# A change to a kernel

A Trainium2 kernel in raw Bass. Each change is traced through the code before it is run; then its result is given, and at the end why.

## The inputs

From the reference program:

~~~python
D_MODEL = 1024
BATCH = 1
SEQ = 512
DEPTH = 2
CTX_LEN = 256
GRID_W = 64
HEAD_DIM = 64
GLA_HEADS = 4
GLA_DK = 32
GLA_DV = 64
GLA_RANK = 16
GLA_TAU = 16.0
GLA_CHUNK = 64
NAT_HEADS = 4
NAT_WIN_ROWS = 8
NAT_WIN_COLS = 16
SWA_Q_HEADS = 8
SWA_KV_HEADS = 2
SWA_WINDOW = 128
SWA_BLOCK = SWA_WINDOW
ROPE_BASE = 10000.0
N_EXPERTS = 16
EXPERT_FF = 1024
CAPACITY_FACTOR = 2
NORM_EPS = 1e-6
GLA_WIDTH = GLA_HEADS * GLA_DV
NAT_WIDTH = NAT_HEADS * HEAD_DIM
SWA_WIDTH = SWA_Q_HEADS * HEAD_DIM
MIX_WIDTH = GLA_WIDTH + NAT_WIDTH + SWA_WIDTH
KV_WIDTHS = (GLA_HEADS * GLA_DK, GLA_WIDTH, GLA_RANK, GLA_RANK, NAT_WIDTH, NAT_WIDTH, SWA_KV_HEADS * HEAD_DIM, SWA_KV_HEADS * HEAD_DIM)
Q_WIDTHS = (GLA_HEADS * GLA_DK, GLA_WIDTH, NAT_WIDTH, SWA_WIDTH)
KV_WIDTH = sum(KV_WIDTHS)
IN_WIDTH = KV_WIDTH + sum(Q_WIDTHS)
kernel_name = 'hybrid_dit_gla_natten_swa_ecmoe'
_drawn_inputs = setup_inputs
def setup_inputs(seed: int = 0) -> dict:
    key = jax.random.key(seed)
    ks = jax.random.split(key, 18)
    def nrm(k, shape, scale):
        return jax.random.normal(k, shape, jnp.float32) * scale
    return {
        'x': nrm(ks[0], (BATCH, SEQ, D_MODEL), 1.0),
        'c': nrm(ks[1], (BATCH, D_MODEL), 1.0),
        'ctx': nrm(ks[2], (BATCH, CTX_LEN, D_MODEL), 1.0),
        'c_ctx': nrm(ks[3], (D_MODEL,), 1.0),
        'w_mod': nrm(ks[4], (DEPTH, D_MODEL, 6 * D_MODEL), 0.5 * D_MODEL ** -0.5),
        'b_mod': nrm(ks[5], (DEPTH, 6 * D_MODEL), 0.02),
        'norm_gains': 1.0 + nrm(ks[6], (DEPTH, 4, D_MODEL), 0.05),
        'w_in': nrm(ks[7], (DEPTH, D_MODEL, IN_WIDTH), D_MODEL ** -0.5),
        'w_out': nrm(ks[8], (DEPTH, MIX_WIDTH, D_MODEL), MIX_WIDTH ** -0.5),
        'gla_a_up': nrm(ks[9], (DEPTH, 2, GLA_RANK, GLA_HEADS * GLA_DK), GLA_RANK ** -0.5),
        'gla_a_bias': 1.0 + nrm(ks[10], (DEPTH, 2, GLA_HEADS * GLA_DK), 0.5),
        'gla_norm': 1.0 + nrm(ks[11], (DEPTH, GLA_DV), 0.05),
        'nat_rpb': nrm(ks[12], (DEPTH, NAT_HEADS, 2 * NAT_WIN_ROWS - 1, 2 * NAT_WIN_COLS - 1), 0.02),
        'swa_sink': nrm(ks[13], (DEPTH, SWA_Q_HEADS), 0.5),
        'w_router': nrm(ks[14], (DEPTH, D_MODEL, N_EXPERTS), D_MODEL ** -0.5),
        'w_gate': nrm(ks[15], (DEPTH, N_EXPERTS, D_MODEL, EXPERT_FF), D_MODEL ** -0.5),
        'w_up': nrm(ks[16], (DEPTH, N_EXPERTS, D_MODEL, EXPERT_FF), D_MODEL ** -0.5),
        'w_down': nrm(ks[17], (DEPTH, N_EXPERTS, EXPERT_FF, D_MODEL), EXPERT_FF ** -0.5),
    }
def setup_inputs(seed=0):
    import zlib
    import numpy as np
    out = dict(_drawn_inputs(seed))
    spreads = {}
    factors = {'nat_rpb': 8.0, 'swa_sink': 8.0}
    for name, (base, spread) in spreads.items():
        noise = np.random.default_rng([zlib.crc32(name.encode()), seed]).standard_normal(out[name].shape)
        drawn = base * np.exp(spread * noise) if base else spread * noise
        out[name] = __import__('jax').numpy.asarray(drawn.astype(out[name].dtype))
    for name, factor in factors.items():
        out[name] = (out[name] * factor).astype(out[name].dtype)
    return out
~~~

## The kernel

This version passes the check below. Parts that the changes do not touch are left out, as marked.

~~~python
import concourse.bass as bass
from concourse import mybir
from contextlib import ExitStack
P = 128
D = 1024
KC = D // P
LAT, CTX = 512, 256
TOK = LAT + CTX
NLT, NCT = LAT // P, CTX // P
NT = NLT + NCT
DEPTH = 2
GRID_W = 64
# ... lines 13 to 70 left out
GK, GQ, NQ, NK, SK, SQ, AL = 0, 1, 2, 4, 6, 7, 11
# ... lines 72 to 74 left out
C_ID, C_MF, C_MB, C_COS, C_SIN, C_ROT, C_HM, C_SUM = 0, 128, 256, 384, 896, 1408, 1536, 1540
# ... lines 76 to 79 left out
PER = {"z": 2, "z_out": 2, "softplus": 2, "scan": 12, "totc": 2, "ke_arg": 2, "ke_exp": 2, "ke": 2,
       "tot_exp": 1, "keT": 3, "keT_out": 1, "dSm": 10, "dS": 5, "state": 10, "rope": 5, "rot": 5,
       "q_arg": 6, "q_exp": 6, "qk": 6, "gla_ms": 1, "gla_rms": 1, "gate_silu": 1, "gate_gain": 1 + NT,
       "gla_o": 1, "router_in": 1, "router_parts": 2, "router_sb": 2,
       "logits": 1, "logit_sub": 1, "logit_exp": 1, "aff": 1, "affT": 1, "picked": 1, "vals": 1, "pickedT": 2, "ptok": 1, "comb": 1 + NLT, "acc": NCT + 1,
       "proj": 2 * NT + 29, "proj_out": 2 * NT + 29, "scores": NT, "masked": NT, "A": NT, "o": NT, "o_out": NT,
# ... lines 86 to 100 left out
def before(name, l, half):
    return sum(PASSES[name][:2 * l + (half == "f")])
def bass_hybrid_dit(nc, x_all, cvec, consts, band_d, iotarow_d, params_d, nat_bias, wstream, xkeep, xn_lat, xn_ctx, acc_lat, acc_ctx, out):
# ... lines 104 to 108 left out
    V, S, T = nc.vector, nc.scalar, nc.tensor
    ctx = ExitStack()
    with ctx:
        def sb(name, n, dt=f32):
            return ctx.enter_context(nc.sbuf_tensor(name, [P, n], dt))
# ... lines 114 to 126 left out
        ps = ctx.enter_context(nc.psum_tensor("ps", [P, 8 * 512], f32))
        def bank(b, n=512, at=0):
            return ps[:, b * 512 + at:b * 512 + at + n]
        def v3(ap, a):
            return ap.rearrange("p (a b) -> p a b", a=a)
        ident = cst[:, C_ID:C_ID + P]
        X = v3(big[:, 0:NT * D], NT)
        GROW = v3(big[:, NT * D:NT * D + 2 * D], 2)
        XN = v3(big[:, 8 * D:8 * D + NT * D], NT)
        FM = v3(big[:, 0:NFM * TOK], NFM)
# ... lines 137 to 139 left out
        ACC = v3(hT[:, :], NT)
# ... lines 141 to 145 left out
        rs = small[:, 16:16 + 12]
# ... lines 147 to 158 left out
        KW = 5 * P
        BIAS = [w(3 * NAT_KEYS * i, 3 * NAT_KEYS) for i in range(2)]
        PR = [w(1536 + KW * i, KW) for i in range(6)]
        PTP = [v3(w(1536 + 6 * KW + 2 * KW * i, 2 * KW), 2) for i in range(2)]
# ... lines 163 to 182 left out
        PT_L, PT_C = [take(512) for _ in range(2)], [take(256) for _ in range(2)]
# ... lines 184 to 191 left out
        YL = [take(512) for _ in range(2)]
# ... lines 193 to 196 left out
        SQUARES, GAIN_X = w(tokens_at, D), w(tokens_at + D, D)
        GROW_F = [w(picked_at + D, D), w(picked_at, D)]
# ... lines 199 to 214 left out
        X_CTX = v3(hT[:, 0:NCT * D], NCT)
        NORM = [big[:, NT * D + t * P:NT * D + (t + 1) * P] for t in range(NLT)] + [hT[:, (NCT * KC + c) * P:(NCT * KC + c + 1) * P] for c in range(NCT)]
        sems = {}
        def sem(name):
            if name not in sems:
                sems[name] = ctx.enter_context(nc.semaphore(name))
            return sems[name]
# ... lines 222 to 252 left out
        def tiles(l):
            return [4, 5, 0, 1, 2, 3] if l < DEPTH - 1 else [0, 1, 2, 3]
# ... lines 255 to 288 left out
        def in_layer(l, p):
            return 0 <= p < pairs(l)
        def is_lat(l, p):
            return in_layer(l, p) and kind_of(l, p)[3] > 0
        def is_mid(l, p):
            return in_layer(l, p) and kind_of(l, p)[3] == 3 * P
        def lat_upto(l, p):
            return sum(is_lat(k, q) for k in range(l + 1) for q in range(pairs(k) if k < l else p + 1))
        def mid_upto(l, p):
            return sum(is_mid(k, q) for k in range(l + 1) for q in range(pairs(k) if k < l else p + 1))
        def head_scores(p, nl):
            s0 = 1536 * (p % 2)
            if not nl:
                return ps[:, s0:s0 + 1024].rearrange("p (j c) -> p j c", j=2)[:, :, 0:CTX]
            a = s0 + 384 - nl
            return ps[:, a:a + 2 * (512 + nl)].rearrange("p (j c) -> p j c", j=2)[:, :, 0:nl + CTX]
# ... lines 305 to 310 left out
        T4, T5, PV, RT = bank(6), v3(bank(7, 256), 2), bank(7, P, 256), bank(7, P, 384)
        def stats(p):
            at_ = 8960 + 16 * (p % 4)
            return {n: w(at_ + 2 * i, 2) for i, n in enumerate(("max", "neg", "sum", "sink", "den", "recip"))}
        STEPS = NT - 1
        F_ORD, B_ORD = [4, 5, 0, 1, 2, 3], [5, 4, 3, 2, 1, 0]
        ZERO_DMAS = 16 * NT
        C_ZERO, ONES_SET = 1, 2
        SUMMED = [NLT, NLT + 1, 1]
# ... lines 320 to 325 stand in the diff
            return 32 * i + 32 * PAIRS * l
        def mod_steps(l, units_done):
            return (2 * KC * units_done) if l == 0 else 2 * KC * len(MOD_DVE[0]) + KC * units_done
        def mod_vectors(l, r):
# ... lines 330 to 337 left out
        def _(sp):
# ... lines 339 to 341 left out
            def used(n):
# ... lines 343 to 345 left out
                elif kind == "m":
                    sp.wait_ge(sem("modrow"), mod_place(k))
                elif kind == "out":
                    sp.wait_ge(sem("wo"), len(tiles(l)) + l * PER["wo"])
# ... lines 350 to 353 left out
            for t in range(NT):
                sp.dma_start(X[:, t, :], x_all[t * P:(t + 1) * P, :]).then_inc(sem(f"x_in{t}"), 16)
# ... lines 356 to 361 left out
            for l in range(DEPTH):
                for j in range(SLOTS):
                    if j < RING:
                        used(last_in(l, turned(l, j)))
                    elif j == SLOTS - 2:
# ... lines 367 to 399 left out
            for t in range(NLT):
                sp.wait_ge(sem("x_ready"), t + 1 + (DEPTH - 1) * NLT)
                sp.dma_start(out[t * P:(t + 1) * P, :], X[:, t, :]).then_inc(sem("stored"), 16)
            sp.wait_ge(sem("stored"), 16 * NLT)
        @block.gpsimd
        def _(pool):
# ... lines 406 to 416 left out
            for l in range(DEPTH):
                us = units(l)
                if l:
                    for t in range(NLT):
                        pool.wait_ge(sem("x_ready"), t + 1)
                        pool.dma_start(xkeep[t * P:(t + 1) * P, :], X[:, t, :]).then_inc(sem("x_saved"), 16)
# ... lines 423 to 443 left out
                pool.memset(BAND[:, 3 * P:3 * P + CTX], 0.0).then_inc(sem("pool_set"), 1)
# ... lines 445 to 453 left out
                for q in range(pairs(l)):
                    pool.wait_ge(sem("recip"), q + 1 + l * PER["recip"])
                    if q >= 2:
                        pool.wait_ge(sem("pv"), q - 1 + l * PER["pv"])
# ... lines 458 to 467 left out
                pool.wait_ge(sem("pv"), pairs(l) + l * PER["pv"])
                for t in tiles(l):
                    src = x_all if l == 0 else xkeep
                    pool.dma_start(X[:, t, :], src[t * P:(t + 1) * P, :]).then_inc(sem(f"x_rows{t}"), 16)
                for i, t in enumerate(tiles(l)):
                    pool.wait_ge(sem("x_mid"), i + 1 + l * PER["x_mid"])
                    pool.wait_ge(sem("xn"), i + 1 + before("xn", l, "f"))
                    pool.dma_start(xkeep[t * P:(t + 1) * P, :], X[:, t, :]).then_inc(sem("x_saved"), 16)
# ... lines 476 to 491 left out
                pool.wait_ge(sem("xn_saved"), 16 * (len(tiles(l)) + l * NT))
# ... lines 493 to 495 left out
                def scatter_add(n):
                    pool.wait_ge(sem("yev"), n + 1)
                    pool.wait_ge(sem("added"), ZERO_DMAS + 32 * n)
                    pool.indirect_dma_start(acc_lat, bass.IndirectOffsetOnAxis(ap=add_l[:, n:n + 1], axis=0), YL[n % 2], None,
                                            compute_op=ALU.add).then_inc(sem("added"), 16)
                    pool.indirect_dma_start(acc_ctx, bass.IndirectOffsetOnAxis(ap=add_c[:, n:n + 1], axis=0), YC[n % 2][:, 0:D // 4], None,
                                            compute_op=ALU.add).then_inc(sem("added"), 16)
                def x_again():
# ... lines 504 to 509 left out
                    for t in range(NLT):
                        pool.dma_start(X[:, t, :], xkeep[t * P:(t + 1) * P, :]).then_inc(sem(f"x_rows{t}"), 16)
                if ctx_too:
# ... lines 513 to 526 left out
                    for t in tiles(l):
                        if t < NLT:
                            src = acc_lat[2 * P * t:2 * P * (t + 1), :].rearrange("(p h) c -> p (h c)", h=2)
                        else:
                            src = acc_ctx[4 * P * (t - NLT):4 * P * (t - NLT + 1), :].rearrange("(p h) c -> p (h c)", h=4)
                        pool.dma_start(XN[:, t, :], src).then_inc(sem(f"x_rows{t}"), 16)
# ... lines 533 to 540 left out
        def _(act):
# ... lines 542 to 548 left out
            def norm_square(l, half, i, t):
                if l and half == "a":
                    if t < NLT:
                        act.wait_ge(sem("x_ready"), t + 1 + (l - 1) * NLT)
# ... lines 553 to 557 left out
            def norm_scale(l, half, i, t):
                act.wait_ge(sem("rms"), i + 1 + before("rms", l, half))
                S.activation(XN[:, t, :], X[:, t, :], ACT.Copy, scale=rs[:, NT + t:NT + t + 1]).then_inc(sem("xn"), 1)
            def x_ctx():
                for k in range(KC):
                    act.wait_ge(sem("xT"), 2 * k + 2)
                    S.activation(hTv[:, k, LAT:TOK], bank(2 * (k % 2) + 1, CTX), ACT.Copy).then_inc(sem("h_ctx"), 1)
# ... lines 565 to 570 left out
            def project_out(l, unit, parts):
                n = n_items(l, unit)
                for dst, b, k, shape in parts:
                    act.wait_ge(sem("proj"), n + 1 + l * PER["proj"])
                    query = NQ <= b < NK or SQ <= b < AL
                    S.activation(dst, shape(bank(n % 4, k)), ACT.Copy, scale=SCALE if query else 1.0).then_inc(sem("proj_out"), 1)
# ... lines 577 to 600 left out
            def gla_keys(l):
                act.wait_ge(sem("keT"), 3 + l * PER["keT"])
                S.activation(w(GX, 12 * P), ps[:, 4 * 512:4 * 512 + 12 * P], ACT.Copy).then_inc(sem("keT_out"), 1)
# ... lines 604 to 611 left out
            def gla_rms(l):
                n = width(l) // P
                for i, t in enumerate(tiles(l)):
# ... lines 615 to 621 left out
            def modrow(g, row, src):
# ... lines 623 to 627 left out
                S.activation(row, src, ACT.Copy).then_inc(sem("modrow_out"), 1)
            def attend(l):
                def exponential(q, j):
                    t, kind, h, nl = kind_of(l, q)
                    st = stats(q)
                    act.wait_ge(sem("max"), q + 1 + l * PER["max"])
# ... lines 634 to 639 stand in the diff
                        act.wait_ge(sem("pv"), q - 1 + l * PER["pv"])
                    S.activation(PTP[q % 2][:, 1, 0:512], T4, ACT.Copy).then_inc(sem("pt1"), 1)
                for p in range(pairs(l) + 2):
                    if in_layer(l, p - 1):
# ... lines 644 to 649 stand in the diff
                            st = stats(p - 1)
                            S.activation(st["sink"], st["sink"], ACT.Exp).then_inc(sem("den"), 1)
                    if l == 0 and p == ATT_AT[-1]:
                        modrow(ATT_GROUP, MODROW, bank(2))
                    if p == pairs(l):
                        nt = width(l) // P
                        act.wait_ge(sem("glaT"), l + 1)
                        S.activation(hTv[:, 0:2, 0:nt * P], v3(ps[:, 0:2 * TOK], 2)[:, :, 0:nt * P], ACT.Copy).then_inc(sem("glaT_out"), 1)
            def gate_rows(l, half):
                n = 2 if l < DEPTH - 1 else 1
                act.wait_ge(sem("grow"), n + before("grow", l, half))
                S.activation(big[:, NT * D:NT * D + n * D], ps[:, 4 * 512:4 * 512 + n * D], ACT.Copy).then_inc(sem("grow_out"), 1)
            def post_att(l):
                ts = tiles(l)
                n = len(ts)
                turned = before("xT", l, "f") + (4 if l < DEPTH - 1 else 0)
                def h_part(k, wch, dst, src):
                    return S.activation(dst, src, ACT.Identity, scale=colv[:, 1, wch, 0, k:k + 1], bias=colv[:, 1, wch, 1, k:k + 1])
                act.wait_ge(sem("cols"), 2 * (2 * l + 1) + 2)
                for i, t in enumerate(ts):
                    act.wait_ge(sem("wo"), i + 1 + l * PER["wo"])
                    square(ps[:, (i % 2) * D:(i % 2) * D + D], SQUARES, ss[:, t:t + 1], "psq")
                    if i == 2 and l < DEPTH - 1:
                        for k in range(KC // 2):
                            act.wait_ge(sem("xT"), k // 2 + 1 + before("xT", l, "f"))
                            last = h_part(k, 1, hTv[:, k, LAT:TOK], bank(4 + k // 2, CTX, k % 2 * CTX))
# ... lines 676 to 686 left out
            def h_next(ks, third):
                at_, wch, b0 = ((LAT, 1, 4), (0, 0, 4), (2 * P, 0, 0))[third]
                for k in ks:
                    last = S.activation(hTv[:, k, at_:at_ + 2 * P], bank(b0, 2 * P, k * 2 * P), ACT.Identity,
                                        scale=colv[:, 0, wch, 0, k:k + 1], bias=colv[:, 0, wch, 1, k:k + 1])
# ... lines 692 to 699 stand in the diff
                else:
                    act.wait_ge(sem("comb"), 2 + t)
                    src = ps[:, (t % 2) * D:(t % 2) * D + D]
                square(src, SQUARES, ss[:, t:t + 1], "psq")
            def next_square(l, t):
                if t < NLT:
                    act.wait_ge(sem("x_ready"), t + 1 + l * NLT)
                    src = X[:, t, :]
                else:
                    act.wait_ge(sem("xc_ready"), t - NLT + 1)
                    src = X_CTX[:, t - NLT, :]
                square(src, SQUARES, ss[:, NT + t:NT + t + 1], "sq")
# ... lines 712 to 726 left out
            def post_last(l):
                S.activation(AFM[:, 15:16], ones[:, 0:1], ACT.Sqrt)
                for t in tiles(l):
                    output_square(l, t)
            def ffn(l):
                ctx_too = l < DEPTH - 1
                nt = len(tiles(l))
                act.wait_ge(sem("router_parts"), 1 + l * PER["router_parts"])
                if ctx_too:
                    S.activation(RPART[:, LAT:TOK], bank(7, CTX), ACT.Copy)
                S.activation(RPART[:, 0:3 * P], bank(6, 3 * P), ACT.Copy).then_inc(sem("router_sb"), 1)
                act.wait_ge(sem("router_parts"), 2 + l * PER["router_parts"])
                S.activation(RPART[:, 3 * P:LAT], bank(4, P), ACT.Copy).then_inc(sem("router_sb"), 1)
# ... lines 740 to 742 left out
                last = S.activation(GROW_F[0], ps[:, 2 * 512:4 * 512], ACT.Copy)
# ... lines 744 to 757 left out
                def outputs(i, e):
                    n = 2 * i + e
                    act.wait_ge(ffn_used[5], n + 1)
                    S.activation(YL[e], bank(6), ACT.Copy, scale=VALT[:, n:n + 1]).then_inc(sem("yev"), 1)
# ... lines 762 to 774 left out
                def expert(i, e, last_pair):
# ... lines 776 to 786 left out
                    else:
                        act.wait_ge(*unit_used(l, i * 2 + e, 5))
                        S.activation(YL[e][0:64, :], bank(3)[0:64, :], ACT.Copy)
                        S.activation(YL[1 - e][64:P, :], bank(3)[64:P, :], ACT.Copy).then_inc(sem("yev"), 1)
# ... lines 791 to 807 left out
            for l in range(DEPTH):
# ... lines 809 to 819 left out
                for t in range(NT):
                    act.wait_ge(sem("proj"), n + 1 + l * PER["proj"])
                    m = 256 if t < NLT else 512
                    S.activation(TM[:, t, TM_GV:TM_GV + m], bank(n % 4, m), ACT.Copy).then_inc(sem("proj_out"), 1)
                    n += 1
                for j in range(3):
                    act.wait_ge(sem("proj"), n + 1 + l * PER["proj"])
                    if j < 2:
                        S.activation(TM[:, 2 * j:2 * j + 2, TM_NV:TM_SV], v3(bank(n % 4), 2), ACT.Copy).then_inc(sem("proj_out"), 1)
                    else:
                        S.activation(NV_LAST, bank(n % 4, 2 * P), ACT.Copy).then_inc(sem("proj_out"), 1)
# ... lines 831 to 835 left out
                S.activation(router[:, :, 0:NE], v3(ringv[:, lap(ru)[0], KC * 384:KC * 400], KC), ACT.Copy).then_inc(sem("router_in"), 1)
                gg = width(l) // P
                for t in range(NT):
                    act.wait_ge(sem("proj"), n + 1 + l * PER["proj"])
                    m = 384 if t < gg else P
                    S.activation(TM[:, t, TM_SV:TM_SV + m], bank(n % 4, m), ACT.Copy).then_inc(sem("proj_out"), 1)
# ... lines 842 to 858 left out
        def _(dve):
            link = Chain(dve, "dve_chain")
# ... lines 861 to 867 left out
            def rms(l, half, i, t):
                dve.wait_ge(sem("sq"), i + 1 + before("sq", l, half))
                V.reciprocal(rs[:, NT + t:NT + t + 1], ss[:, NT + t:NT + t + 1]).then_inc(sem("rms"), 1)
            def mod_out(g, src):
# ... lines 872 to 876 left out
                V.tensor_tensor(v3(modc[:, l * 96 + a:l * 96 + a + n], n // 2), v3(src[:, 8 * n0:8 * n1], n // 2),
                                prm[:, b0:b0 + n // 2].unsqueeze(2).broadcast_to([P, n // 2, 2]), ALU.add).then_inc(sem("mod_out"), 1)
# ... lines 879 to 890 left out
            def h_lat():
                dve.wait_ge(sem("h_t"), KC)
                for k in range(KC):
                    V.tensor_scalar(hTv[:, k, 0:LAT], hTv[:, k, 0:LAT], colv[:, 0, 0, 0, k:k + 1], colv[:, 0, 0, 1, k:k + 1],
                                    ALU.mult, ALU.add).then_inc(sem("h_t"), 1)
# ... lines 896 to 918 left out
            def gla_decay(l):
# ... lines 920 to 924 left out
                for d in range(2):
                    V.tensor_scalar(E[d][:, LAT:TOK], bank(6, CTX, CTX * d), bias[d], None, ALU.add).then_inc(sem("z_out"), 1)
# ... lines 927 to 945 left out
            def gla_state(l):
# ... lines 947 to 957 left out
                def step(i):
# ... lines 959 to 964 left out
                    for d, order in enumerate((F_ORD, B_ORD)):
                        a, b = order[i], order[i + 1]
                        V.scalar_tensor_tensor(STATE[d][:, b, :], STATE[d][:, a, :], grs[:, 6 * d + a:6 * d + a + 1],
                                               bank(4 + i % 2, 256, 256 * d), ALU.mult, ALU.add).then_inc(sem("state"), 1)
# ... lines 969 to 974 left out
            def rope(l, i):
# ... lines 976 to 979 left out
                V.tensor_tensor(FM[:, b, 0:LAT], FM[:, b, 0:LAT], ROT, ALU.add).then_inc(sem("rope"), 1)
# ... lines 981 to 993 left out
            def gla_queries(l):
# ... lines 995 to 997 left out
                for d in range(2):
                    for i in range(3):
                        dve.wait_ge(sem("q_exp"), 3 * d + i + 1 + l * PER["q_exp"])
                        src = FM[:, GK, 0:n] if i == 1 else q
                        V.scalar_tensor_tensor(E[3 * d + i][:, 0:n], E[3 * d + i][:, 0:n], 1.0 if i == 1 else DK ** -0.5,
                                               src, ALU.mult, ALU.mult).then_inc(sem("qk"), 1)
                dve.wait_ge(sem("qk"), 6 + l * PER["qk"])
            def gla_out(l):
                ts = tiles(l)
                def output(i):
                    dve.wait_ge(sem("o"), i + 1 + l * PER["o"])
                    V.tensor_copy(glao[:, ts[i] * 256:(ts[i] + 1) * 256], bank(6 + i % 2, 256)).then_inc(sem("o_out"), 1)
                by_head = v3(ps[:, 0:GLA_H * 512], GLA_H)
                for i in range(len(ts)):
# ... lines 1012 to 1019 left out
                    V.tensor_tensor(A_SB[i % 2], A_SB[i % 2], A_TMP, ALU.add).then_inc(sem("A"), 1)
# ... lines 1021 to 1024 left out
            def attend(l):
# ... lines 1026 to 1028 left out
                def masks(p):
                    t, kind, h, nl = kind_of(l, p)
                    if kind == "n":
                        b = BIAS[h // 2]
                        return [b[:, 0:nl + CTX], b[:, NAT_KEYS:NAT_KEYS + CTX + nl]]
                    if t == 0:
                        return [BAND[:, P:3 * P + CTX], v3(BAND[:, CTX:6 * P + CTX], 2)[:, :, P:3 * P]]
                    if t == NLT - 1:
                        return [v3(BAND[:, 0:6 * P], 2)[:, :, 0:2 * P], BAND[:, 3 * P:5 * P + CTX]]
                    return [BAND[:, 0:3 * P + CTX], BAND[:, 3 * P:6 * P + CTX]]
                def masked_scores(p):
# ... lines 1040 to 1045 left out
                    for j, mask in enumerate(masks(p)):
                        dst, scores = PR[2 * (p % 3) + j][:, 0:nl + CTX], head_scores(p, nl)[:, j, :]
                        if len(mask.shape) == 3:
                            dst, scores = v3(dst, 2), v3(scores, 2)
                        last = V.tensor_tensor_reduce(dst, scores, mask, 1.0, -3.0e38, ALU.add, ALU.max, stats(p)["max"][:, j:j + 1])
                    link(last)
                def maxima(p):
# ... lines 1053 to 1057 left out
                    else:
                        link(V.reduce_max(st["max"], head_scores(p, nl), AX))
                    if kind == "s":
                        link(V.scalar_tensor_tensor(st["neg"], st["max"], -1.0, sinks(nsink[:, l * SWA_H:(l + 1) * SWA_H], h), ALU.mult, ALU.min))
                        p0 = l * PARAMS + P_SINK
                        V.tensor_tensor(st["sink"], sinks(prm[:, p0:p0 + SWA_H], h), st["neg"], ALU.add).then_inc(sem("max"), 1)
                    else:
                        V.tensor_scalar(st["neg"], st["max"], -1.0, None, ALU.mult).then_inc(sem("max"), 1)
                def first_turned(q):
# ... lines 1067 to 1076 stand in the diff
                def reciprocals(q):
                    st = stats(q)
                    dve.wait_ge(sem("exp"), 2 * q + 2 + l * PER["exp"])
                    den = st["sum"]
                    if kind_of(l, q)[1] == "s":
                        done = sum(kind_of(k, r)[1] == "s" for k in range(l + 1) for r in range(pairs(k) if k < l else q + 1))
                        dve.wait_ge(sem("den"), done)
                        link(V.tensor_tensor(st["den"], st["sum"], st["sink"], ALU.add))
                        den = st["den"]
                    V.reciprocal(st["recip"], den).then_inc(sem("recip"), 1)
                def mix(q):
                    t, kind, h, nl = kind_of(l, q)
                    dve.wait_ge(sem("pv"), q + 1 + l * PER["pv"])
                    r = RBC[q % 2]
                    link(V.tensor_copy(r, RT))
                    if kind == "n" and nl:
                        dst = by_column(hTv[:, 2 + h // 2, 0:LAT], False)[:, 16 * t:16 * (t + 1), :]
                        V.tensor_tensor(dst, by_column(PV, True), by_column(r, True), ALU.mult).then_inc(sem("mix"), 1)
                    else:
                        k = 2 + h // 2 if kind == "n" else 4 + h // 2
                        V.tensor_tensor(hTv[:, k, t * P:(t + 1) * P], PV, r, ALU.mult).then_inc(sem("mix"), 1)
# ... lines 1098 to 1104 stand in the diff
                    if in_layer(l, p - 2):
                        reciprocals(p - 2)
                    if p < pairs(l):
                        maxima(p)
# ... lines 1109 to 1123 left out
            def post_att(l):
                ts = tiles(l)
                n = len(ts)
                turned = before("xT", l, "f") + (4 if l < DEPTH - 1 else 0)
                def h_part(k, wch, dst, src):
                    return V.tensor_scalar(dst, src, colv[:, 1, wch, 0, k:k + 1], colv[:, 1, wch, 1, k:k + 1], ALU.mult, ALU.add)
# ... lines 1130 to 1134 left out
                for i, t in enumerate(ts):
# ... lines 1136 to 1141 left out
                    link(V.reciprocal(rs[:, t:t + 1], ss[:, t:t + 1]))
                    V.scalar_tensor_tensor(GAIN_X, ps[:, (i % 2) * D:(i % 2) * D + D], rs[:, t:t + 1], GROW[:, 0 if t < NLT else 1, :],
                                           ALU.mult, ALU.mult).then_inc(sem("y_used"), 1)
                    dve.wait_ge(sem("y_used"), i + 1 + before("y_used", l, "a"))
                    dve.wait_ge(sem(f"x_rows{t}"), X_BACK[l])
                    V.tensor_tensor(X[:, t, :], X[:, t, :], GAIN_X, ALU.add).then_inc(sem("x_mid"), 1)
# ... lines 1148 to 1167 left out
            def post_middle(l):
                def sums_ctx(c):
                    acc = v3(XN[:, NLT + c, :], 4)
                    V.tensor_tensor(acc, acc, v3(ps[:, 0:4 * 512], 4)[:, :, c * CTX:(c + 1) * CTX], ALU.add).then_inc(sem("acc"), 1)
                def new_x(i):
                    t = tiles(l)[i]
                    dve.wait_ge(sem("psq"), i + 1 + before("psq", l, "f"))
                    link(V.reciprocal(rs[:, t:t + 1], ss[:, t:t + 1]))
                    if t < NLT:
                        src = XN[:, t, :] if t in SUMMED else ps[:, (t % 2) * D:(t % 2) * D + D]
                        V.scalar_tensor_tensor(XN[:, t, :], src, rs[:, t:t + 1], GROW_F[0], ALU.mult, ALU.mult)\
                            .then_inc(sem("y_used"), 1)
                        dve.wait_ge(sem("y_used"), t + 1 + before("y_used", l, "f"))
                        dve.wait_ge(sem(f"x_rows{t}"), X_AGAIN[l])
                        V.tensor_tensor(X[:, t, :], X[:, t, :], XN[:, t, :], ALU.add).then_inc(sem("x_ready"), 1)
                    else:
                        link(V.scalar_tensor_tensor(XN[:, t, :], XN[:, t, :], rs[:, t:t + 1], GROW_F[1], ALU.mult, ALU.mult))
                        V.tensor_tensor(X_CTX[:, t - NLT, :], X_CTX[:, t - NLT, :], XN[:, t, :], ALU.add).then_inc(sem("xc_ready"), 1)
                def normal(i):
                    t = tiles(l)[i]
                    dve.wait_ge(sem("sq"), i + 1 + before("sq", l + 1, "a"))
                    link(V.reciprocal(rs[:, NT + t:NT + t + 1], ss[:, NT + t:NT + t + 1]))
                    V.tensor_scalar(NORM[t], ident, rs[:, NT + t:NT + t + 1], None, ALU.mult).then_inc(sem("xn"), 1)
                for t in range(NLT, NT):
                    dve.wait_ge(sem(f"x_rows{t}"), ACC_READ_CTX)
                dve.wait_ge(sem("comb"), 1)
# ... lines 1194 to 1200 left out
                dve.wait_ge(sem("comb"), 3)
                V.tensor_tensor(XN[:, 1, :], XN[:, 1, :], ps[:, D:2 * D], ALU.add).then_inc(sem("acc"), 1)
# ... lines 1203 to 1212 left out
                dve.wait_ge(sem("xT"), 2 + before("xT", l + 1, "a"))
                h_next(range(KC // 2), 1)
                dve.wait_ge(sem("xT"), 3 + before("xT", l + 1, "a"))
# ... lines 1216 to 1237 stand in the diff
                for q in range(4):
                    V.memset(PART[32 * q:32 * q + 32, 0:1], float(q // 2))
                    last = V.memset(PART[32 * q:32 * q + 32, 1:2], float(q))
                link(last)
# ... lines 1242 to 1244 left out
                link(V.reduce_max(st[:, 0:nt], lg, AX))
                V.tensor_tensor(LOG[:, 0:nt, :], lg, st[:, 0:nt].unsqueeze(2).broadcast_to([P, nt, NE]), ALU.subtract)\
                    .then_inc(sem("logit_sub"), 1)
                link(V.memset(AFF, -1.0))
                dve.wait_ge(sem("logit_exp"), 1 + l * PER["logit_exp"])
                link(V.reduce_sum(st[:, 8:8 + nt], LOG[:, 0:nt, :], AX))
                link(V.reciprocal(st[:, 8:8 + nt], st[:, 8:8 + nt]))
# ... lines 1252 to 1260 left out
                link(V.tensor_copy(a[0], ps[0:m, 7 * 512:7 * 512 + 2 * P]))
                for r in range(CAP_L // 8):
                    sl = slice(8 * r, 8 * r + 8)
                    src, dst = a[r % 2], a[(r + 1) % 2]
                    link(V.max(VALS[0:m, sl], src))
                    found = V.max_index(idxu[0:m, sl], VALS[0:m, sl], src)
                    link(V.match_replace(dst, VALS[0:m, sl], src, -1.0) if r + 1 < CAP_L // 8 else found)
                wide = [(0, 2, slice(0, CAP_L)), (32, 2, slice(None, None, -1))] + ([(64, 1, slice(0, CAP_C))] if ctx_too else [])
                for src, dst, done in ((VALS, VALW, "vals"), (idxu, IDXW, "picked")):
                    for r0, n, order in wide:
                        picks = src[r0:r0 + NE, order].rearrange("p (t c) -> p t c", t=n).unsqueeze(2).broadcast_to([NE, n, 4, 32])
# ... lines 1272 to 1276 left out
                link(V.tensor_copy(part, val_t[:, :, 32:32 + NE]))
# ... lines 1278 to 1309 left out
            def ffn(l):
# ... lines 1311 to 1335 left out
                def add(i, begins):
                    for c in range(per):
                        t, half = tiles(l)[c // 2], c % 2
                        dve.wait_ge(sem("comb"), i * per + (c + 1 + l * PER["comb"]))
                        d = ACC[:, t, half * 512:half * 512 + 512]
                        if begins:
                            V.tensor_copy(d, bank(COMB_BANKS[c % 3])).then_inc(sem("acc"), 1)
                        else:
                            V.tensor_tensor(d, d, bank(COMB_BANKS[c % 3]), ALU.add).then_inc(sem("acc"), 1)
# ... lines 1345 to 1367 left out
                def closing(i, e):
                    dve.wait_ge(sem("table_in"), 48)
                    V.tensor_scalar(PT_L[0], IOTAR, IDXT[:, NE - 1:NE], None, ALU.is_equal)
                    V.tensor_scalar(PT_C[0], IOTAR[:, 0:CTX], IDXT[:, 32 + NE - 1:32 + NE], None, ALU.is_equal).then_inc(sem("ptok"), 1)
# ... lines 1372 to 1389 left out
                if not ctx_too:
                    dve.wait_ge(sem("acc"), LAST_ACC)
# ... lines 1392 to 1424 left out
        def _(pe):
# ... lines 1426 to 1522 left out
            def gla_z(l):
                pe.wait_ge(sem("proj_out"), n_items(l, 1) + l * PER["proj_out"])
                for d in range(2):
                    aup = prm[:, l * PARAMS + P_AUP + d * P:l * PARAMS + P_AUP + (d + 1) * P]
                    T.matmul(bank(4 + d), aup, FM[:, AL, 0:LAT], start=True, stop=True)
                    T.matmul(bank(6, CTX, CTX * d), aup, FM[:, AL, LAT:TOK], start=True, stop=True).then_inc(sem("z"), 1)
# ... lines 1529 to 1553 left out
            def gla_out(l):
# ... lines 1555 to 1558 left out
                ts = tiles(l)
# ... lines 1560 to 1584 left out
            def attend(l):
# ... lines 1586 to 1596 left out
                def scores_local(p):
# ... lines 1598 to 1603 left out
                    T.matmul(both[:, 0, nl + P:nl + CTX], q[0], k[0][:, LAT + P:TOK], start=True, stop=True).then_inc(sem("even_c1"), 1)
# ... lines 1605 to 1620 left out
                def turn_first(q):
                    lat = is_lat(l, q)
                    pe.wait_ge(sem("exp"), 2 * q + (1 if lat else 2) + l * PER["exp"])
                    if q:
                        pe.wait_ge(sem("pt0"), q + l * PER["pt0"])
# ... lines 1626 to 1629 left out
                    for j in range(4):
                        src = PR[2 * (q % 3)][:, j * P:(j + 1) * P] if lat else PR[2 * (q % 3) + j // 2][:, (j % 2) * P:(j % 2 + 1) * P]
                        last = T.transpose(T4[:, j * P:(j + 1) * P], src, ident)
                    last.then_inc(sem("turn0"), 1)
                def turn_second(q):
                    pe.wait_ge(sem("exp"), 2 * q + 2 + l * PER["exp"])
                    pe.wait_ge(sem("pt0"), q + 1 + l * PER["pt0"])
# ... lines 1637 to 1648 left out
                def products(q):
                    pe.wait_ge(sem("pt0"), q + 1 + l * PER["pt0"])
# ... lines 1651 to 1663 left out
                    T.transpose(RT, RWIDE[q % 2], ident).then_inc(sem("pv"), 1)
# ... lines 1665 to 1724 left out
            def w_out(l):
                ctx_too = l < DEPTH - 1
                for i in range(1, len(tiles(l))):
                    if i >= 2:
                        pe.wait_ge(sem("y_used"), i - 1 + before("y_used", l, "a"))
# ... lines 1730 to 1774 left out
            def keep_busy(n):
                for _ in range(n):
                    T.matmul(bank(6), ident, cst[:, C_COS:C_COS + LAT], start=True, stop=True)
            def route(l):
                for t in [t for t in sorted(tiles(l)) if t != 3] + [3]:
# ... lines 1780 to 1784 left out
                for j in range(2):
                    last = T.transpose(ps[0:m, 7 * 512 + j * P:7 * 512 + (j + 1) * P], AFF[:, j, 0:m], ident)
# ... lines 1787 to 1791 left out
                for t in range(2):
                    last = T.transpose(bank(4, m, t * m), VALW[0:m, t * P:(t + 1) * P], ident[0:m, 0:m])
                last.then_inc(sem("pickedT"), 1)
                pe.wait_ge(sem("picked"), 1 + l * PER["picked"])
                for t in range(2):
                    last = T.transpose(bank(5, m, t * m), IDXW[0:m, t * P:(t + 1) * P], ident[0:m, 0:m])
                last.then_inc(sem("pickedT"), 1)
                keep_busy((4, 3)[l])
            def ffn(l):
                ctx_too = l < DEPTH - 1
                nt = len(tiles(l))
                per = 2 * nt
                def combine(i, cs, wait_hid=None):
                    for c in cs:
                        t, half = tiles(l)[c // 2], c % 2
                        if c >= 3:
                            pe.wait_ge(sem("acc"), i * per + (c - 2 + l * PER["acc"]))
                        elif c == 1 and wait_hid is not None:
                            pe.wait_ge(sem("hid"), wait_hid)
                        ob = bank(COMB_BANKS[c % 3])
                        last = T.matmul(ob, PT_L[half][:, t * P:(t + 1) * P], YL[half], start=True, stop=True)
                        last.then_inc(sem("comb"), 1)
                def combine_ctx():
                    pe.wait_ge(sem("ptok"), 1)
                    pe.wait_ge(sem("yev_ctx"), 1)
                    for c in range(NCT):
                        for q in range(4):
# ... lines 1819 to 1824 stand in the diff
                    if closing:
                        pe.wait_ge(sem("xs_ctx"), i * 2 + (e + 1))
                    elif not ctx_too and e and not first:
                        pe.wait_ge(sem("acc"), i * per + l * PER["acc"])
# ... lines 1829 to 1864 left out
                    elif ctx_too:
# ... lines 1866 to 1875 left out
                        up_lat(3).then_inc(sem("up_lat"), 1)
                        up_ctx(2).then_inc(ffn_used[2], 1)
                        up_ctx(3).then_inc(ffn_used[3], 1)
                    else:
# ... lines 1880 to 1885 stand in the diff
                        combine(i - 1, range(per), i * 2 + (e + 1 + l * NE))
                    if not closing:
                        pe.wait_ge(sem("ht"), i * 2 + (e + 1 + l * NE))
                    if e or l or not first:
# ... lines 1890 to 1915 left out
                    elif ctx_too:
# ... lines 1917 to 1936 left out
                        for e in range(2):
                            expert(i, e, False, False)
                for e in range(2):
                    expert(PAIRS - 1, e, False, True)
# ... lines 1941 to 1954 stand in the diff
                    if t == 0:
                        pe.wait_ge(sem("acc"), NCT)
                    elif t == 2:
                        pe.wait_ge(sem("y_used"), 1 + before("y_used", l, "f"))
                    elif t == 3:
                        pe.wait_ge(sem("acc"), NCT + 1)
                    if not summed:
                        pe.wait_ge(sem(f"x_rows{t}"), ACC_READ)
                        for h in range(2):
                            T.matmul(bank(2 * (t % 2) + h), ident, XN[:, t, h * 512:(h + 1) * 512], start=True, stop=False)
                    if t == 0:
                        pe.wait_ge(sem("yev"), NE)
                    for h in range(2):
                        r = slice(64 * h, 64 * h + 64)
                        last = T.matmul(bank(2 * (t % 2) + h), PT_L[0][r, t * P:(t + 1) * P], YL[1][r, :], start=summed, stop=True)
                    last.then_inc(sem("comb"), 1)
                def turn_next(i, b0):
                    t = tiles(l)[i]
                    pe.wait_ge(sem("xn"), i + 1 + before("xn", l + 1, "a"))
                    src = X[:, t, :] if t < NLT else X_CTX[:, t - NLT, :]
                    return [T.matmul(bank(b0, P, k * 2 * P + i % 2 * P), src[:, k * P:(k + 1) * P], NORM[t], start=True, stop=True) for k in range(KC)]
# ... lines 1976 to 1985 left out
                pe.wait_ge(sem("y_used"), NLT + before("y_used", l, "f"))
# ... lines 1987 to 2132 left out
~~~

## The check

Each version is built for the chip and then run in the instruction-level simulator with its race detector on. The run must end, and the outputs must be finite and agree with the reference within bounds. A version can fail by a data race, a semaphore race, a deadlock, NaN or inf, wrong values, a read of memory that it has not written, or a refusal by the build. The simulator fills memory that was never written with NaN and refuses most reads of bytes that still belong to an earlier tile.

## Change 1, to the kernel above

~~~diff
--- before.py
+++ after.py
@@ -320,6 +320,9 @@
         def acc_total(l):
             return len(tiles(l)) * 2 * PAIRS
         COMB_BANKS = (7, 0, 1)
+        LAST_BANKS = (4, 6, 0, 2)
+        def last_sums(t):
+            return ps[:, LAST_BANKS[t] * 512:LAST_BANKS[t] * 512 + D]
         X_BACK, ACC_READ, X_AGAIN, ACC_READ_CTX = (16, 64), 32, (48, 80), 48
         LAST_COMB, LAST_ACC = PER["comb"] + (PAIRS - 1) * 2 * NLT, PER["acc"] + (PAIRS - 1) * 2 * NLT
         def fetched(l, i):
@@ -634,6 +637,11 @@
                     dst = PR[2 * (q % 3) + j][:, 0:nl + CTX]
                     S.activation(dst, dst if nl else head_scores(q, nl)[:, j, :], ACT.Exp, bias=st["neg"][:, j:j + 1],
                                  accum_out=st["sum"][:, j:j + 1]).then_inc(sem("exp"), 1)
+                def both_turned(q):
+                    act.wait_ge(sem("turn0"), q + 1 + l * PER["turn0"])
+                    if q >= 2:
+                        act.wait_ge(sem("pv"), q - 1 + l * PER["pv"])
+                    S.activation(PTP[q % 2][:, :, 0:CTX], v3(T4, 2), ACT.Copy).then_inc(sem("pt0"), 1)
                 def second_turned(q):
                     act.wait_ge(sem("turn1"), lat_upto(l, q))
                     if q >= 2:
@@ -644,6 +652,8 @@
                         exponential(p - 1, 0)
                     if is_lat(l, p - 2):
                         second_turned(p - 2)
+                    elif in_layer(l, p - 2):
+                        both_turned(p - 2)
                     if in_layer(l, p - 1):
                         exponential(p - 1, 1)
                         if kind_of(l, p - 1)[1] == "s":
@@ -692,8 +702,8 @@
                 return last
             def output_square(l, t):
                 if l == DEPTH - 1:
-                    act.wait_ge(sem("acc"), LAST_ACC + t + 1)
-                    src = ACC[:, t, :]
+                    act.wait_ge(sem("comb"), LAST_COMB + t + 1)
+                    src = last_sums(t)
                 elif t in SUMMED:
                     act.wait_ge(sem("acc"), SUMMED.index(t) + 1)
                     src = XN[:, t, :]
@@ -1067,10 +1077,7 @@
                     dve.wait_ge(sem("turn0"), q + 1 + l * PER["turn0"])
                     if q >= 2:
                         dve.wait_ge(sem("pv"), q - 1 + l * PER["pv"])
-                    if is_lat(l, q):
-                        V.tensor_copy(PTP[q % 2][:, 0, 0:512], T4).then_inc(sem("pt0"), 1)
-                    else:
-                        V.tensor_copy(PTP[q % 2][:, :, 0:CTX], v3(T4, 2)).then_inc(sem("pt0"), 1)
+                    V.tensor_copy(PTP[q % 2][:, 0, 0:512], T4).then_inc(sem("pt0"), 1)
                 def fifth_turned(q):
                     dve.wait_ge(sem("pv"), q + l * PER["pv"])
                     V.tensor_copy(PTP[q % 2][:, :, 512:KW], T5).then_inc(sem("pt5"), 1)
@@ -1098,7 +1105,7 @@
                 for p in range(pairs(l) + 4):
                     if is_mid(l, p - 3):
                         fifth_turned(p - 3)
-                    if in_layer(l, p - 2):
+                    if is_lat(l, p - 2):
                         first_turned(p - 2)
                     if in_layer(l, p - 4):
                         mix(p - 4)
@@ -1216,22 +1223,18 @@
                 h_next(range(KC // 2), 2)
             def post_last(l):
                 ts = tiles(l)
-                def last_add(i):
-                    t = ts[i]
-                    dve.wait_ge(sem("comb"), LAST_COMB + i + 1)
-                    c = 2 * (i % 2)
-                    V.tensor_tensor(ACC[:, t, :], ACC[:, t, :], ps[:, c * 512:c * 512 + D], ALU.add).then_inc(sem("acc"), 1)
-                last_add(0)
-                last_add(1)
+                def gained(t):
+                    dve.wait_ge(sem("comb"), LAST_COMB + t + 1)
+                    V.tensor_tensor(ACC[:, t, :], last_sums(t), GROW_F[0], ALU.mult).then_inc(sem("y_used"), 1)
+                gained(0)
                 for i, t in enumerate(ts):
+                    if i + 1 < len(ts):
+                        gained(t + 1)
                     dve.wait_ge(sem("psq"), i + 1 + before("psq", l, "f"))
                     link(V.reciprocal(rs[:, t:t + 1], ss[:, t:t + 1]))
-                    link(V.scalar_tensor_tensor(GAIN_X, ACC[:, t, :], rs[:, t:t + 1], GROW_F[0], ALU.mult, ALU.mult))
+                    dve.wait_ge(sem("y_used"), i + 1 + before("y_used", l, "f"))
                     dve.wait_ge(sem(f"x_rows{t}"), X_AGAIN[l])
-                    V.tensor_tensor(X[:, t, :], X[:, t, :], GAIN_X, ALU.add).then_inc(sem("x_ready"), 1)
-                    dve.wait_ge(sem("x_ready"), t + 1 + l * NLT)
-                    if i + 2 < len(ts):
-                        last_add(i + 2)
+                    V.scalar_tensor_tensor(X[:, t, :], ACC[:, t, :], rs[:, t:t + 1], X[:, t, :], ALU.mult, ALU.add).then_inc(sem("x_ready"), 1)
             def route(l):
                 nt = len(tiles(l))
                 ctx_too = l < DEPTH - 1
@@ -1819,6 +1822,13 @@
                             r = slice(32 * q, 32 * q + 32)
                             last = T.matmul(bank(q, CTX, c * CTX), PT_C[0][r, c * P:(c + 1) * P], YC[1][r, 0:D // 4], start=True, stop=True)
                     last.then_inc(sem("comb"), 1)
+                def sums_so_far(t):
+                    for h in range(2):
+                        T.matmul(bank(LAST_BANKS[t] + h), ident, ACC[:, t, h * 512:(h + 1) * 512], start=True, stop=False)
+                def last_pair_sums(t):
+                    for h in range(2):
+                        last = T.matmul(bank(LAST_BANKS[t] + h), PT_L[h][:, t * P:(t + 1) * P], YL[h], start=False, stop=True)
+                    last.then_inc(sem("comb"), 1)
                 def expert(i, e, first, last_pair):
                     closing = ctx_too and last_pair and e == 1
                     pe.wait_ge(sem("xs"), i * 2 + (e + 1 + l * NE))
@@ -1880,6 +1890,9 @@
                         for j in range(4):
                             unit_in(j)
                             up_lat(j).then_inc(used(j), 1)
+                            if e and last_pair and j in (1, 3):
+                                pe.wait_ge(sem("acc"), LAST_ACC)
+                                sums_so_far((1, 0)[j // 2])
                     if not ctx_too and e == 0 and not first:
                         pe.wait_ge(sem("yev"), i * 2 + l * NE)
                         pe.wait_ge(sem("ptok"), i + l * PER["ptok"])
@@ -1941,14 +1954,14 @@
                 if ctx_too:
                     last_middle(l)
                 else:
+                    sums_so_far(2)
                     pe.wait_ge(sem("yev"), NE + l * NE)
                     pe.wait_ge(sem("ptok"), PAIRS + l * PER["ptok"])
-                    for i, t in enumerate(tiles(l)):
-                        if i >= 2:
-                            pe.wait_ge(sem("acc"), LAST_ACC + i - 1)
-                        for h in range(2):
-                            last = T.matmul(bank(2 * (i % 2) + h), PT_L[h][:, t * P:(t + 1) * P], YL[h], start=True, stop=True)
-                        last.then_inc(sem("comb"), 1)
+                    last_pair_sums(0)
+                    last_pair_sums(1)
+                    sums_so_far(3)
+                    last_pair_sums(2)
+                    last_pair_sums(3)
             def last_middle(l):
                 def whole(t):
                     summed = t in SUMMED
~~~

### Trace

1. The hunks, in order.
 - (a) `LAST_BANKS = (4, 6, 0, 2)` and `last_sums(t)` are new: t=0 takes banks 4-5, t=1 6-7, t=2 0-1, t=3 2-3.
 - (b) ACT gains `both_turned(q)`: reads T4 (bank 6), writes `PTP[q % 2]`, increments `pt0`.
 - (c) ACT's `attend` calls it for pairs without latent keys.
 - (d) `output_square` in the last layer reads PSUM `last_sums(t)` on `comb` instead of SBUF ACC on `acc`.
 - (e) DVE `first_turned` loses its context branch.
 - (f) Its call is now guarded by `is_lat`.
 - (g) `post_last`: `gained(t)` multiplies PSUM by `GROW_F[0]` into ACC; one fused instruction updates X.
 - (h) PE gains `sums_so_far` and `last_pair_sums`.
 - (i) The last expert calls `sums_so_far(1)` after up unit 1 and `sums_so_far(0)` after unit 3.
 - (j) The tail handles t=2 and t=3 and closes all four groups.

2. Shapes and legality of (b). T4 is `bank(6)`, 512 columns; `v3(T4, 2)` is [128, 2, 256], and the destination `[:, :, 0:CTX]` is [128, 2, 256]. ACT may read PSUM and write SBUF. The call range `pairs(l) + 2` reaches p-2 = pairs-1, so no context pair is lost, and `is_lat`/`elif in_layer` partitions the pairs. This closes.

3. `pt0` now has two incrementing engines. Can an increment for q+1 stand in for one for q? A copy for q+1 waits `turn0` at q+2. PE makes that increment in `turn_first(q+1)` after `pe.wait_ge(sem("pt0"), q + 1 + ...)`. So copy q has completed before copy q+1 can begin, on whichever engine. Example: copy 1 needs `turn0` 2, which needs `pt0` 1. `products(q)` waits `pt0` at q+1, so the last pair of a layer is covered before the next layer. The same chain separates ACT's and DVE's reads of bank 6. No semaphore race here.

4. PTP reuse. `both_turned(q)` waits `pv` at q-1, so the products of q-2 are complete, and those came after the previous copy. For q below 2 there is no `pv` wait, as in the removed branch; older work in the region lies behind `turn0`, which follows `exp` and `max`. Who used those bytes in the GLA part is in lines left out.

5. Removing DVE's `turn0` wait: does it expose PR? DVE writes PR for p only after scores of p, and ACT's exponential writes PR for a context pair. ACT's `both_turned(q-3)` runs at trip q-1, before `exponential(q, 0)` at trip q+1, so ACT carries the removed order itself. For DVE the link is scores(p) following `turn_first(p-3)` on PE; the PE loop is partly left out, but the Trainium skill's TensorE page states that matmuls start and complete in program order. Nothing visible breaks.

6. Can ACT block PE? At trip p ACT has issued both exponentials of p-2 (trip p-1) and the first of p-1. `turn_first(p-2)` needs `exp` 2(p-2)+2, already issued, and `pt0` p-2. The pre-existing `second_turned(p-2)` in the same place waits for an even later PE step. No cycle is visible.

7. Counts for (i). In layer 1 `per` = 8 and there are eight pairs, so `LAST_ACC` = 3 + 7·8 = 59. At the last pair's e=1, i=7, the printed wait `i * per + l * PER["acc"]` is also 59. ACC then holds the first seven pairs, and combine's use of banks 7, 0, 1 has been read. `sums_so_far(1)` writes banks 6-7 and `sums_so_far(0)` 4-5.

8. Could the rest of the expert overwrite these groups? ACT's `outputs` reads bank 6, but its wait `n + 1` has no layer term. The other branch uses `unit_used(l, ...)` and reads bank 3, writing both YL halves as layer 1's combine needs. So the printed lines point to bank 3 for layer 1's down result. The banks of the up and gate products are left out. For the tail, `sums_so_far(3)` writes bank 3 only after `yev` at 2·NE, when ACT has emptied it.

9. Accumulation. `sums_so_far` has start=True and stop=False, and `last_pair_sums` start=False on the same full bank. Each t has its own two banks, so no group clears another's bits. ACC is read through the identity before `gained(t)` overwrites ACC, ordered by `comb`.

10. Values of (g). ACC becomes sum·gain; X gets ACC·rs + X, equal to the old formula. `psq` now squares the PSUM sum, the same quantity. `y_used` is waited at i+1 before ACC is read; for i=0 that is `gained(0)`, with `gained(1)` issued ahead. `GROW_F[0]` was written by ACT earlier than the last `yev`, which PE awaited before `comb`. `x_ready` still gets four increments. The operands are one PSUM and one SBUF tensor, which is legal.

11. Who reads `last_sums(0)`, and in what order? ACT: `act.wait_ge(sem("comb"), LAST_COMB + t + 1)` followed by `square(src, ...)`. DVE: `dve.wait_ge(sem("comb"), LAST_COMB + t + 1)` followed by `V.tensor_tensor(ACC[:, t, :], last_sums(t), ...)`. For t=0 both are released by the same increment and read banks 4 and 5, all 128 partitions, 1024 columns. DVE's `psq` wait comes after `gained(0)` and `gained(1)`, and ACT never waits on `y_used` here. Neither engine is ordered with the other.

12. Is a read against a read harmless? By data, yes: no byte changes. By bank, no: the Trainium skill's PSUM page says two engines on one bank and quadrant collide, ScalarE read with VectorE read included, and the colliding readers mostly get wrong data. The trips for t=1 repeat it: `gained(1)` follows `gained(0)` on DVE while ACT goes from t=0 to t=1. For t=2, `gained(2)` waits first for `psq` of t=0 only, so it too may meet ACT in banks 0-1.

13. Did the earlier form have this? Before, DVE alone read the bank and ACT squared the SBUF ACC after `acc`. In layer 0's `new_x`, DVE waits `psq` before it reads the same PSUM sums. The change drops precisely this kind of order.

14. Weighing. Attention copies, counts, accumulation and arithmetic hold on the printed lines. The overlap of ACT's square and DVE's `gained(0)` on banks 4-5 is released by one increment, so it is to be expected on nearly every schedule. The open point is whether the check counts two readers as a bank conflict; the hardware rule does. The unseen expert banks are a lesser risk. The forecast is a PSUM bank conflict in the last layer's tail.

Verdict before the run: it fails with a data race (chance of passing: 42 in 100).

### Result

The version failed with a data race.

~~~text
PsumBankConflict: PSUM bank conflict (core 0): Activation READ(ps) and the earlier DVE READ(ps) both use PSUM bank 4, partitions 0-31, and nothing orders them: the earlier instruction is DVE instruction #1593 and engine Activation is only synchronized with DVE instructions through #1592.
Prior Instruction I-5236 : DVE TensorTensor wait:S[comb]>=62 out=[dt.float32@hT_set:[[6144, 128], [1, 1024]]] in=[dt.float32@ps_set+2048:[[4096, 128], [1, 1024]], dt.float32@work_set+7936:[[10752, 128], [1, 1024]]] op=AluOpType.mult  update:S[y_used]++1
Current Instruction I-2473 : ACT Activation wait:S[comb]>=62 out=[dt.float32@work_set+1536:[[10752, 128], [1, 1024]], dt.float32@small_set:[[88, 128], [1, 1]]] in=[dt.float32@ps_set+2048:[[4096, 128], [1, 1024]], 0, 0.03125, 0] func=ActivationFunctionType.Square  update:S[act_chain]++1
~~~

## Trying a fix

Steps 11 and 12 found it: `comb` at 62, which is `LAST_COMB` 61 plus 1, releases both ACT's Square and DVE #1593, `gained(0)`, on bank 4. A `psq` wait inside `gained` orders both readers for all four tiles.

~~~diff
--- before.py
+++ after.py
@@ -1225,4 +1225,5 @@
                 ts = tiles(l)
                 def gained(t):
+                    dve.wait_ge(sem("psq"), t + 1 + before("psq", l, "f"))
                     dve.wait_ge(sem("comb"), LAST_COMB + t + 1)
                     V.tensor_tensor(ACC[:, t, :], last_sums(t), GROW_F[0], ALU.mult).then_inc(sem("y_used"), 1)
~~~

DVE now reads the banks of tile t only after the `psq` increment that follows ACT's square of t, so the two never meet there. The count is the one the loop already uses, since t equals i in the last layer. ACT waits on no `y_used` here, so no cycle arises. ACT's next square uses other banks. What remains is a later fault in the tail or in left-out lines, which seems unlikely. Chance of passing: 88 in 100.

The patched version passed the check.

The run confirms the added order in the simulator; the patched version was not run on a chip. The patch cures the fault and keeps the fused update. It gives up the overlap of ACT's square with `gained` of the same tile, which is the fault itself. As `gained(t + 1)` stands ahead of the update of X on DVE, X of tile t, for t from 0 to 2, now also waits for the square of t+1, which the rule does not ask. That `psq` follows the square rests on the left-out body of `square`, with which the pass agrees.

## Why change 1 failed

The deciding rule, that two engines may not access one bank and quadrant at the same time, reads included, and that semaphores have to guard it, stands in the Trainium skill's PSUM page. Before the change DVE alone read these sums, and ACT squared ACC in SBUF after `acc`. On a chip both reads could return wrong data whenever they overlap (not run).

The trace in hindsight. The forecast was right. Steps 11 and 12 decided it. The result settles step 14's open point, whether the check counts two readers: it does. The overlaps that step 12 adds for t=1 and t=2 follow from the same missing order, and t=3 shares it, since `gained(3)` waited only for `psq` up to t=1. The patched version has none of them. Steps 4, 5 and 8 rested partly on left-out lines: the earlier users of the PTP bytes, the PE attention loop and the expert's banks. The patched version keeps those parts of the change unaltered and met no fault there in the simulator.

To carry over. When a change lets two different engines access one PSUM bank and quadrant, even if both only read, check that semaphore waits put one access after the other, in either order. A shared wait on the producing matmul does not order two readers, and accesses of one bank and quadrant by two engines collide when they overlap.
